# A change to a kernel

A Trainium2 kernel in raw Bass. Each change is traced through the code before it is run; then its result is given, and at the end why.

## The inputs

From the reference program:

~~~python
D_MODEL = 1024
BATCH = 1
SEQ = 128
DEPTH = 2
DEC_BATCH = 1
DEC_SEQ = 512
PAST_LEN = 256
GRID_W = 64
HEAD_DIM = 64
W_A = D_MODEL // 4
W_B = D_MODEL // 2
W_C = D_MODEL - W_A - W_B
H_A = W_A // HEAD_DIM
HD_A = HEAD_DIM
RWKV_DECAY_LORA = 64
RWKV_ICLR_LORA = 64
RWKV_GATE_LORA = 128
DECAY_SCALE = 0.606531
H_B = W_B // HEAD_DIM
DV = HEAD_DIM
DK = HEAD_DIM // 2
ROPE_PAIRS = DK // 4
ROPE_BASE = 10000.0
Q_BLOCK = 128
LRU_BW = HEAD_DIM
LRU_BLOCKS = W_C // LRU_BW
CONV_W = 4
CONV_LEFT = 2
LRU_C = 8.0
PEER_HEADS = 8
PEER_N_KEYS = 128
PEER_TOPK = 16
PEER_DQ = 256
N_EXPERTS = PEER_N_KEYS ** 2
PEER_BLOCK = 128
D_IN = 3 * W_A + 3 * W_B + 2 * W_C
SPLIT_POINTS = (W_A, 2 * W_A, 3 * W_A, 3 * W_A + W_B, 3 * W_A + 2 * W_B, 3 * W_A + 3 * W_B, 3 * W_A + 3 * W_B + W_C)
RMS_EPS = 1e-6
GN_EPS = 64e-5
kernel_name = 'hybrid_diffusion_rwkv7_diffattn_rglru_peer_step'
~~~

The reference program's inputs, by name, type and shape:

~~~text
x_prompt: float32 [1, 128, 1024]
x_sample: float32 [1, 512, 1024]
c: float32 [1, 1024]
cache_k: float32 [1, 2, 8, 256, 64]
cache_v: float32 [1, 2, 8, 256, 64]
state_rwkv: float32 [1, 2, 2, 4, 64, 64]
state_lru: float32 [1, 2, 2, 256]
c_ctx: float32 [1024]
mod_w: float32 [2, 1024, 6144]
mod_b: float32 [2, 6144]
norm1_g: float32 [2, 1024]
norm2_g: float32 [2, 1024]
w_in: float32 [2, 1024, 2816]
w_out: float32 [2, 1024, 1024]
rwkv_w0: float32 [2, 2, 256]
rwkv_wA: float32 [2, 2, 1024, 64]
rwkv_wB: float32 [2, 2, 64, 256]
rwkv_a0: float32 [2, 2, 256]
rwkv_aA: float32 [2, 2, 1024, 64]
rwkv_aB: float32 [2, 2, 64, 256]
rwkv_gA: float32 [2, 1024, 128]
rwkv_gB: float32 [2, 128, 256]
rwkv_kk: float32 [2, 256]
rwkv_ka: float32 [2, 256]
rwkv_rk: float32 [2, 4, 64]
rwkv_ln_g: float32 [2, 256]
diff_lq1: float32 [2, 32]
diff_lk1: float32 [2, 32]
diff_lq2: float32 [2, 32]
diff_lk2: float32 [2, 32]
diff_subln_g: float32 [2, 64]
lru_conv_w: float32 [2, 4, 256]
lru_conv_b: float32 [2, 256]
lru_wa: float32 [2, 2, 4, 64, 64]
lru_ba: float32 [2, 2, 256]
lru_wx: float32 [2, 2, 4, 64, 64]
lru_bx: float32 [2, 2, 256]
lru_lambda: float32 [2, 2, 256]
peer_wq: float32 [2, 1024, 2048]
peer_keys: float32 [2, 8, 2, 128, 128]
peer_u: float32 [2, 16384, 1024]
peer_v: float32 [2, 16384, 1024]
final_norm_g: float32 [1024]
~~~

## The kernel

This version passes the check below. Parts that the changes do not touch are left out, as marked.

~~~python
import itertools
from contextlib import ExitStack
import numpy as np
import concourse.bass as bass
from concourse import mybir
F32 = mybir.dt.float32
# ... lines 7 to 12 stand in the diff
P = 128
D = 1024
DEPTH = 2
NS = 512
NPR = 128
NT = NS + NPR
TILES = NT // P
PAST = 256
GRID_W = 64
KC = D // P
HD = 64
CA = 2
HA = 4
HB = 8
CB = 4
DK = 32
CC = 2
DECAY_SCALE = 0.606531
CH = 64
PH = 8
TOPK = 16
NKEY = 128
# ... lines 35 to 45 left out
for _n, _w in (("ident", P), ("ones", P), ("bones", P), ("iota", P), ("perm", P), ("maskF", P), ("maskB", P),
# ... lines 47 to 58 left out
class Counter:
    def __init__(self, eng, sem):
        self.eng, self.sem, self.n = eng, sem, 0
    def did(self, inst):
        inst.then_inc(self.sem, 1)
        self.n += 1
    def wait(self):
        self.eng.wait_ge(self.sem, self.n)
    def upto(self, n):
        self.eng.wait_ge(self.sem, n)
    def then(self, inst):
        self.did(inst)
        self.wait()
# ... lines 72 to 96 left out
    def sb(self, st, name, shape, dt=F32):
        self.n += 1
        return st.enter_context(self.nc.sbuf_tensor(f"{name}_{self.n}", shape, dt))
class LayerVectors:
# ... lines 101 to 110 left out
    def shifts(self, ve):
# ... lines 112 to 114 left out
        mod_shifts(g, self.c, g.modE[:, bass.ds(self.l * 2 * KC, 2 * KC), :], 0, 2 * KC, (0, "n1", 1))
    def products(self, ve):
        g, c = self.g, self.c
        lq = self.v("lq").rearrange("p (a k) -> p a k", a=4)
        for i in range(2):
            c.then(ve.tensor_tensor(g.tiny[:, 8:8 + DK], lq[:, 2 * i, :], lq[:, 2 * i + 1, :], ALU.mult))
            c.then(ve.tensor_reduce(g.tiny[:, i:i + 1], g.tiny[:, 8:8 + DK], AX.X, ALU.add))
    def exps(self, act):
# ... lines 123 to 126 left out
        nc.scalar.activation(g.nsp2[:, :], self.v("lam"), ACT.Exp, scale=-1.0).then_inc(self.lam_exp, 1)
        act.wait_ge(self.lam_exp, 1)
        nc.scalar.activation(g.nsp[:, :], g.nsp2[:, :], ACT.Ln, bias=1.0).then_inc(self.sp, 1)
    def scalars(self, ve):
        g, c, v = self.g, self.c, self.v
        ve.wait_ge(self.ex, 1)
        c.then(ve.tensor_tensor(g.lam[:, 0:1], g.tiny[:, 2:3], g.tiny[:, 3:4], ALU.subtract))
        c.then(ve.tensor_tensor(g.lam[:, 0:1], g.lam[:, 0:1], v("laminit"), ALU.add))
        c.then(ve.tensor_scalar(g.lam[:, 1:2], g.lam[:, 0:1], -1.0, None, ALU.mult))
        c.then(ve.tensor_scalar(g.lam[:, 2:3], v("laminit"), -1.0, 1.0, ALU.mult, ALU.add))
        c.then(ve.tensor_tensor(g.lam[:, 3:4], g.lam[:, 2:3], v("sub"), ALU.mult))
        c.then(ve.tensor_scalar(g.omka[:, :], v("ka"), -1.0, 1.0, ALU.mult, ALU.add))
        ve.wait_ge(self.sp, 1)
        c.then(ve.tensor_scalar(g.nsp[:, :], g.nsp[:, :], -LRU_C, None, ALU.mult))
# ... lines 141 to 146 left out
def gemm(g, name, weights, n_out, R, SR, rhs, take, source, prefetch=None):
    nc = g.nc
    w_in = [g.sem(f"{name}_w_loaded{i}") for i in range(R)]
    w_hi, w_lo, ready, taken = (g.sem(f"{name}_{x}") for x in ("w_high", "w_low", "sums_ready", "sums_taken"))
    with ExitStack() as st, nc.Block() as block:
        before = source(st)
# ... lines 153 to 165 left out
        def _(act):
            act.sem_inc(ready, SR)
            def high(i, j):
# ... lines 169 to 171 left out
                nc.scalar.activation(hi[:, j % SR, :, :], raw[:, j, :, :], ACT.Copy).then_inc(w_hi, 1)
# ... lines 173 to 182 left out
        def _(pe):
# ... lines 184 to 188 left out
            def column(i, j):
                pe.wait_ge(w_lo, i * R + (j + 1 + R))
                pe.wait_ge(taken, i * R + (j + 1))
# ... lines 192 to 209 left out
        def _(ve):
            ve.sem_inc(taken, R)
            def low(i, j):
# ... lines 213 to 215 left out
                ve.tensor_tensor(lo[:, s, :, :], raw[:, j, :, :], hi[:, s, :, :].bitcast(F32), ALU.subtract).then_inc(w_lo, 1)
            def turn(i, last):
                for j in range(R):
                    ve.wait_ge(ready, i * R + (j + 1 + SR))
                    take(ve, i * R + j, g.ps[:, 2 * j:2 * j + 2, 0:H2]).then_inc(taken, 1)
# ... lines 221 to 235 left out
class Modulation:
    def __init__(self, g, st, weights, out, n, ring, name="mod"):
# ... lines 238 to 242 left out
        self.used, self.row, self.turned, self.taken = (
# ... lines 244 to 261 left out
    def turn(self, pe, i):
        pe.wait_ge(self.row, i + 1)
        if i >= 1:
            pe.wait_ge(self.taken, i)
# ... lines 266 to 269 left out
    def take_row(self, act, i):
# ... lines 271 to 273 left out
        self.g.nc.scalar.activation(self.rows[:, i % 2, :], self.g.ps[:, 5 + i % 2, :], ACT.Copy).then_inc(self.row, 1)
    def take_columns(self, act, i):
        n = MP // P
        act.wait_ge(self.turned, i + 1)
        self.g.nc.scalar.activation(self.out[:, i * n:(i + 1) * n, :], self.g.ps[:, 7, 0:2 * n], ACT.Copy).then_inc(self.taken, 1)
# ... lines 279 to 318 left out
def mod_shifts(g, c, products, first, n, norm):
    v, ve = g.v, c.eng
    c.then(ve.tensor_tensor(g.modT[:, first:first + n, :], products,
                            v("mod_b", first, first + n).unsqueeze(2).broadcast_to([P, n, 2]), ALU.add))
    i, name, part = norm
    c.then(ve.tensor_scalar(g.gain[:, i, :, :], g.modT[:, part * KC:(part + 1) * KC, :], 1.0, None, ALU.add))
    c.then(ve.tensor_tensor(g.gain[:, i, :, :], g.gain[:, i, :, :], v(name).unsqueeze(2).broadcast_to([P, KC, 2]), ALU.mult))
def norm_programs(g, st, name, out, gain, shift, squares, low=None, kept=None, roots=None, chunks=None):
    nc = g.nc
    sq_ready, sum_ready, r_ready, steps = (g.sem(f"{name}_{x}") for x in ("squared", "summed", "root", "steps"))
    log_ready, scaled, normed, lowed = (g.sem(f"{name}_{x}") for x in ("log", "scaled", "normed", "low"))
# ... lines 330 to 335 left out
    def scalar(act):
# ... lines 337 to 339 left out
        nc.scalar.activation(rs[:, 0, :], rs[:, 1, :], ACT.Exp, scale=-0.5).then_inc(r_ready, 1)
        for kc in range(KC):
            act.wait_ge(scaled, kc + 1)
            for c, (a, b) in enumerate(((0, NS), (NS, NT))):
                last = nc.scalar.activation(raw(kc)[:, a:b], raw(kc)[:, a:b], ACT.Identity,
                                            scale=gain(kc, c), bias=shift(kc, c) if shift else 0.0)
            last.then_inc(normed, 1)
            if low is not None:
                act.wait_ge(normed, 2 * kc + 1)
                nc.scalar.activation(out[:, kc, :], raw(kc), ACT.Copy).then_inc(normed, 1)
# ... lines 350 to 355 left out
    def vector(ve):
        c = Counter(ve, steps)
        ve.wait_ge(sum_ready, KC)
        c.did(ve.tensor_scalar(rs[:, 0, :], g.flat[:, 0:NT], 1.0 / D, RMS_EPS, ALU.mult, ALU.add))
        ve.wait_ge(r_ready, 1)
        def lower(kc):
            ve.wait_ge(normed, 2 * kc + 2)
            ve.tensor_tensor(low[:, kc, :], raw(kc), out[:, kc, :].bitcast(F32), ALU.subtract).then_inc(lowed, 1)
        for kc in range(KC):
            if low is not None and kept is None and kc >= 3:
                ve.wait_ge(lowed, kc - 2)
            ve.tensor_tensor(raw(kc), g.xT[:, kc, :], rs[:, 0, :], ALU.mult).then_inc(scaled, 1)
# ... lines 368 to 373 left out
def split_programs(g, name, src, hi, lo):
    nc = g.nc
    high, low = g.sem(f"{name}_high"), g.sem(f"{name}_low")
    def highs(act, chunks):
        for kc in chunks:
            nc.scalar.activation(hi[:, kc, :], src[:, kc, :], ACT.Copy).then_inc(high, 1)
    def lows(ve, chunks):
        for kc in chunks:
            ve.wait_ge(high, kc + 1)
            ve.tensor_tensor(lo[:, kc, :], src[:, kc, :], hi[:, kc, :].bitcast(F32), ALU.subtract).then_inc(low, 1)
    first, rest = range(KC // 2), range(KC // 2, KC)
    return {"scalar_first": lambda act: highs(act, first), "scalar": lambda act: highs(act, rest), "tensor": lambda pe: None,
            "vector_first": lambda ve: lows(ve, first), "vector": lambda ve: lows(ve, rest), "chunk_low": low}
# ... lines 387 to 391 left out
class Recurrence:
# ... lines 393 to 401 left out
        self.last = g.sb(st, "last", [P, 2, CC])
# ... lines 403 to 419 left out
    def convolve(self, ve, k, c):
        w = lambda j: self.g.v("convw", 2 * j + c, 2 * j + c + 1)
        x, o = self.g.proj[:, X0 + c, :], self.xc[c]
        k.then(ve.tensor_scalar(o, x, w(2), self.g.v("convb", c, c + 1), ALU.mult, ALU.add))
        for j in (0, 1, 3):
# ... lines 425 to 431 left out
            k.wait()
# ... lines 433 to 444 left out
    def on_scalar(self, act, column, taken, vectors):
        nc, v = self.g.nc, self.g.v
        sums = self.g.flat[:, 1024 * PROJ_RING:1024 * PROJ_RING + NT]
        if column == 4:
            act.wait_ge(taken, 4)
# ... lines 450 to 459 left out
        for u, first in enumerate(self.GATE_COLUMN):
# ... lines 461 to 468 left out
            if column == first + 1:
# ... lines 470 to 473 left out
                nc.scalar.activation(self.a[u], ga, ACT.Exp, scale=decay).then_inc(self.a_steps, 1)
                nc.scalar.activation(self.h[u], ga, ACT.Tanh, scale=decay).then_inc(self.a_steps, 1)
    def a_steps_of(self, u, root):
        before = [x for x in range(4) if self.GATE_COLUMN[x] + 1 <= self.GATE_COLUMN[u] + (2 if root else 1)]
        roots = [x for x in range(4) if self.GATE_COLUMN[x] + 3 <= self.GATE_COLUMN[u] + (3 if root else 1)]
        return 2 * len(before) + len(roots)
    def on_vector(self, ve, k, column, taken):
        v = self.g.v
        if column in (2, 3):
            ve.wait_ge(taken, column - 1)
            self.convolve(ve, k, column - 2)
        for u, first in enumerate(self.GATE_COLUMN):
# ... lines 486 to 488 left out
            if column == first + 4:
                k.wait()
                ve.wait_ge(self.a_steps, self.a_steps_of(u, True))
                k.then(ve.tensor_tensor(gi, ga, gi, ALU.mult))
# ... lines 493 to 498 left out
                k.wait()
                e = NT - 1 if dr == 0 else NS
                ve.tensor_copy(self.last[:, dr, c:c + 1], h[:, e:e + 1]).then_inc(self.finished, 1)
                if dr:
                    ve.wait_ge(self.gel, c + 1)
                    ve.wait_ge(self.finished, u + 1)
                    k.then(ve.tensor_tensor(h, h, self.h[u - 1], ALU.add))
                    x = self.g.proj[:, G0 + c, :]
                    k.did(ve.tensor_tensor(x, x, h, ALU.mult))
        for u, first in enumerate(self.GATE_COLUMN):
            c, dr = divmod(u, 2)
            ga, gi, a, h = self.ga[u], self.gi[u], self.a[u], self.h[u]
            if column == first + 2:
                ve.wait_ge(self.a_steps, self.a_steps_of(u, False))
                k.then(ve.tensor_tensor(ga, a, a, ALU.mult))
                k.then(ve.scalar_tensor_tensor(h, ga, 1.0, h, ALU.add, ALU.mult))
                ve.tensor_scalar(ga, h, -1.0, None, ALU.mult).then_inc(self.roots_in, 1)
                k.did(ve.tensor_tensor(gi, gi, self.xc[c], ALU.mult))
def proj_stage(g, l):
# ... lines 518 to 520 left out
    w_hi, w_lo, ready, taken, steps = (g.sem(f"proj_{x}") for x in ("w_high", "w_low", "sums_ready", "sums_taken", "lru_steps"))
    vt_ready, vt_taken = g.sem("vtok_ready"), g.sem("vtok_taken")
    loaded, rot, cosd, sind, added = (g.sem(f"rope_{x}") for x in ("consts_loaded", "rotated", "cos_done", "sin_done", "added"))
    with ExitStack() as st, nc.Block() as block:
# ... lines 525 to 551 left out
        def _(pool):
            lru.zero_weights(pool)
            pool.wait_ge(loaded, 32)
            pool.wait_ge(taken, NPROJ)
# ... lines 556 to 573 left out
        def _(act):
            def high(n):
                act.wait_ge(w_in[n % W], 16 * (n // W + 1))
                slot_free(act, n)
                nc.scalar.activation(hi[:, n % W, :, :], raw[:, n % W, :, :], ACT.Copy).then_inc(w_hi, 1)
# ... lines 579 to 584 left out
            for n in range(NPROJ):
                lru.on_scalar(act, n, taken, vectors)
# ... lines 587 to 590 left out
        def _(pe):
# ... lines 592 to 604 left out
            for n in range(R, NPROJ):
                pe.wait_ge(w_lo, n + 1)
                pe.wait_ge(taken, n - R + 1)
# ... lines 608 to 613 left out
            def rotate(c):
                if c == 0:
                    pe.wait_ge(loaded, 32)
                    pe.wait_ge(taken, NPROJ)
# ... lines 618 to 620 left out
            for i in range(NV):
                pe.wait_ge(w_lo, NPROJ + 2 * i + 2)
                at = value_slots(i)[1]
                for t in range(TILES):
                    n = i * TILES + t
                    bank = n % (2 * R)
                    if n < 2 * R:
                        pe.wait_ge(taken, NPROJ - R + bank // 2 + 1)
# ... lines 629 to 638 left out
        def _(ve):
            k = Counter(ve, steps)
            def low(n):
                ve.wait_ge(w_hi, n + 1)
                ve.tensor_tensor(lo[:, n % W, :, :], raw[:, n % W, :, :], hi[:, n % W, :, :].bitcast(F32), ALU.subtract).then_inc(w_lo, 1)
            def rotated(c):
                scale = DK ** -0.5 if Q0 + c < B0 else 1.0
                ve.wait_ge(rot, c + 1)
                ve.scalar_tensor_tensor(tmp[:, 1, c % 2, :], g.ps[:, 2 * R + c % 2, :], scale, cs[:, 1, :], ALU.mult, ALU.mult).then_inc(sind, 1)
                ve.wait_ge(sind, c + 1)
                ve.wait_ge(cosd, c + 1)
                ve.scalar_tensor_tensor(g.proj[:, Q0 + c, 0:NS], tmp[:, 0, c % 2, :], scale, tmp[:, 1, c % 2, :],
# ... lines 651 to 657 left out
            for n in range(NPROJ):
                ve.wait_ge(ready, n + 1)
                if PROJ_ORDER[n] in range(Q0 + 2, X0):
                    k.wait()
                ve.tensor_copy(g.proj[:, PROJ_ORDER[n], :].rearrange("p (h n) -> p h n", n=H2),
                               g.ps[:, 2 * (n % R):2 * (n % R) + 2, 0:H2]).then_inc(taken, 1)
# ... lines 664 to 666 left out
                lru.on_vector(ve, k, n, taken)
            ve.wait_ge(taken, NPROJ)
# ... lines 669 to 684 left out
def rwkv_prepare(g, l, keep, mod):
# ... lines 686 to 691 left out
    with ExitStack() as st, nc.Block() as block:
# ... lines 693 to 742 left out
        def _(act):
            nc.scalar.activation(g.proj[:, LW, :], g.proj[:, LW, :], ACT.Tanh).then_inc(first, 1)
            nc.scalar.activation(g.proj[:, LG, :], g.proj[:, LG, :], ACT.Sigmoid).then_inc(first, 1)
            for c in range(CC):
                nc.scalar.activation(g.outT[:, CA + CB + c, :], g.proj[:, G0 + c, :], ACT.Copy).then_inc(moved, 1)
            act.wait_ge(moved, CC)
            n = 0
            for q, dst, bias in ((0, lw, "w0"), (1, aa, "a0")):
                for i in range(4):
                    act.wait_ge(zs, n + 1)
                    nc.scalar.activation(dst[:, i, :], g.flat[:, 1024 * (n % 2):1024 * (n % 2) + NT], ACT.Sigmoid,
# ... lines 754 to 758 left out
            for c in range(CA):
                act.wait_ge(kk_logs, c + 1)
                nc.scalar.activation(norms[c], squares[c], ACT.Exp, scale=-0.5).then_inc(roots, 1)
            def exponentials(i):
                act.wait_ge(logs, 2 * i + 2)
                nc.scalar.activation(e[:, i % 2, 2, :], e[:, i % 2, 0, :], ACT.Exp, scale=-1.0).then_inc(exps, 1)
# ... lines 765 to 768 left out
            for c in range(CA):
                n = 10 + c
                act.wait_ge(zs, n + 1)
                nc.scalar.activation(gt[:, c, :], g.flat[:, 1024 * (n % 2):1024 * (n % 2) + NT], ACT.Copy).then_inc(z_tk, 1)
# ... lines 773 to 780 left out
        def _(ve):
            k = Counter(ve, kks)
            ve.wait_ge(loaded, 48)
            for c in range(CA):
                k.then(ve.tensor_scalar(kk[:, c, :], g.proj[:, K0 + c, :], v("kk", c, c + 1), None, ALU.mult))
                ve.tensor_tensor(squares[c], kk[:, c, :], kk[:, c, :], ALU.mult).then_inc(sq, 1)
            def log_sums(i):
# ... lines 788 to 795 left out
                ve.tensor_tensor(e[:, i % 2, 1, :], e[:, i % 2, 0, :], lw[:, i, :], ALU.subtract).then_inc(logs, 1)
            def tiled(x):
                return x.rearrange("p (t n) -> p t n", n=P)
            def key_scale(i):
                c, kh = i % CA, g.proj[:, KH0 + i, :]
                k.then(ve.tensor_scalar(kh, aa[:, i, :], v("ka", c, c + 1), g.omka[:, c:c + 1], ALU.mult, ALU.add))
                k.did(ve.tensor_tensor(kh, kh, g.proj[:, K0 + c, :], ALU.mult))
            def key_sums(c):
                n = 8 + c
                ve.wait_ge(zs, n + 1)
                ve.tensor_scalar(norms[c], g.flat[:, 1024 * (n % 2):1024 * (n % 2) + NT], 1e-12, None, ALU.max).then_inc(kk_tk, 1)
# ... lines 807 to 810 left out
            k.then(ve.tensor_scalar(lw[:, :, :], lw[:, :, :], -DECAY_SCALE, None, ALU.mult))
# ... lines 812 to 825 left out
            k.wait()
            bonus(0)
            bonus(1)
            for i in range(4):
# ... lines 830 to 835 left out
                k.wait()
# ... lines 837 to 861 left out
def mix_stage(g, l, keep):
# ... lines 863 to 869 left out
    s_ready, m_ready, e_done, r_ready, scaled = (
# ... lines 871 to 873 left out
    A, B, C, W, S = 0, 1, 2, 3, 4
    OUT = CA * P
    with ExitStack() as st, nc.Block() as block:
# ... lines 877 to 1119 left out
        def _(act):
# ... lines 1121 to 1126 left out
            def scale_second(u):
                act.wait_ge(r_ready, u + 1)
                nc.scalar.activation(flat_probs(u, 1), flat_probs(u, 1), ACT.Copy, scale=sm[:, u % 2, 3:4]).then_inc(scaled, 1)
            def take_turned(u, k):
# ... lines 1131 to 1134 left out
                nc.scalar.activation(pt[:, u % 2, keys], g.ps[:, W, 0:keys.stop - keys.start], ACT.Copy).then_inc(pt_ready, 1)
            def take_keys(n):
                act.wait_ge(bt_ready, n)
                nc.scalar.activation(bt[:, (n - 1) % 2, :, :].rearrange("p i n -> p (i n)"), g.ps[:, (B, C)[n % 2], :], ACT.Copy).then_inc(bt_taken, 1)
            def take(slot, step, name):
                if name.startswith("square"):
                    act.wait_ge(ready, slot + 1)
                    n = int(name[6:])
                    if n == 1:
                        nc.scalar.activation(pw, by_unit(A), ACT.Copy).then_inc(bya, 1)
                        take_keys(2 * step + 2)
                    else:
                        nc.scalar.activation(pwt[:, (n + 1) % 2, :, :], by_unit(C), ACT.Copy).then_inc(bya, 1)
                elif name == "lower":
                    take_keys(2 * step + 1)
                elif name == "inverse":
                    act.wait_ge(tok_ready, step + 1)
                    nc.scalar.activation(tv[:, :, :], g.ps[:, B, :].rearrange("p (i n) -> p i n", i=2), ACT.Copy).then_inc(tok_taken, 1)
# ... lines 1153 to 1168 left out
        def _(ve):
# ... lines 1170 to 1174 left out
            def take(step, name, sums):
# ... lines 1176 to 1206 left out
                else:
# ... lines 1208 to 1213 left out
                    else:
                        o.then(ve.tensor_tensor(szt[:, :, :, :].rearrange("p d c n -> p d (c n)"), sz[:, :, :, :].rearrange("p d c n -> p d (c n)"),
# ... lines 1216 to 1223 left out
                        if i == 1:
                            for dr in range(2):
                                out = g.outT[:, 0:CA, ts[dr] * P:(ts[dr] + 1) * P]
                                o.wait()
# ... lines 1228 to 1234 left out
            def weights(u):
                ve.wait_ge(e_done, 2 * u + 2)
                o.then(ve.reciprocal(sm[:, u % 2, 2:4], sm[:, u % 2, 0:2]))
                ve.tensor_scalar(sm[:, u % 2, 3:4], sm[:, u % 2, 3:4], g.lam[:, 1:2], None, ALU.mult).then_inc(r_ready, 1)
            def combine(u):
                ve.wait_ge(scaled, u + 1)
# ... lines 1241 to 1250 left out
            o.then(ve.memset(g.outT[:, 0:CA, :], 0.0))
# ... lines 1252 to 1276 left out
def mix_finish(g, l, keep):
    nc, v = g.nc, g.v
    ar, gt, pc = keep
    sq, sums, taken, logs, roots, bonus, steps, late = (
        g.sem(f"tail_{x}") for x in ("squared", "summed", "taken", "logs", "roots", "bonus_in", "steps", "mod_late_steps"))
    MEANS, SQUARES, BONUS = 0, CA, CA + CB + CA
    with ExitStack() as st, nc.Block() as block:
# ... lines 1284 to 1286 left out
        flat = lambda n: g.flat[:, 1024 * (n % 2):1024 * (n % 2) + NT]
# ... lines 1288 to 1291 left out
        def _(pe):
            def sum_heads(n, src):
                if n >= 2:
                    pe.wait_ge(taken, n - 1)
# ... lines 1296 to 1309 left out
        def _(act):
            for c in range(CB):
                nc.scalar.activation(s[:, c, :], g.outT[:, CA + c, :], ACT.Square).then_inc(sq, 1)
            for c in range(CA):
                act.wait_ge(taken, MEANS + c + 1)
                nc.scalar.activation(s[:, CB + c, :], g.outT[:, c, :], ACT.Square).then_inc(sq, 1)
            for c in range(CB + CA):
                act.wait_ge(taken, SQUARES + c + 1)
                nc.scalar.activation(s[:, c, :], s[:, c, :], ACT.Ln).then_inc(logs, 1)
            for c in range(CB + CA):
                act.wait_ge(logs, c + 1)
                nc.scalar.activation(s[:, c, :], s[:, c, :], ACT.Exp, scale=-0.5).then_inc(roots, 1)
# ... lines 1322 to 1324 left out
        def _(ve):
            k = Counter(ve, steps)
            for c in range(CA):
                ve.wait_ge(sums, MEANS + c + 1)
                ve.scalar_tensor_tensor(g.outT[:, c, :], flat(MEANS + c), -1.0 / HD, g.outT[:, c, :], ALU.mult, ALU.add).then_inc(taken, 1)
# ... lines 1330 to 1332 left out
            for c in range(CB + CA):
                ve.wait_ge(sums, SQUARES + c + 1)
                ve.tensor_scalar(s[:, c, :], flat(SQUARES + c), 1.0 / HD, SUB_EPS if c < CB else GN_EPS, ALU.mult, ALU.add).then_inc(taken, 1)
            for c in range(CA):
                ve.wait_ge(sums, BONUS + c + 1)
                ve.tensor_tensor(bo[:, c, :], flat(BONUS + c), g.proj[:, V0 + c, :], ALU.mult).then_inc(taken, 1)
# ... lines 1339 to 1342 left out
            ve.wait_ge(taken, BONUS + CA)
# ... lines 1344 to 1346 left out
            k.wait()
            for c in range(CA):
                k.did(ve.tensor_tensor(g.outT[:, c, :], g.outT[:, c, :], bo[:, c, :], ALU.add))
            k.wait()
            for c in range(CA):
                k.did(ve.tensor_tensor(g.outT[:, c, :], g.outT[:, c, :], gt[:, c, :], ALU.mult))
            ve.wait_ge(mod.taken, mod.n)
            mod_shifts(g, Counter(ve, late), g.modL[:, :, :], 2 * KC, 4 * KC, (1, "n2", 4))
def residual_take(g, part):
    def take(ve, oc, sums):
        for a, b in ((0, H2), (H2, NS), (NS, NT)):
            c, h = int(a >= NS), a // H2
            x = g.xT[:, bass.ds(oc, 1), a:b]
            i = ve.scalar_tensor_tensor(x, sums[:, h:h + 1, a - h * H2:b - h * H2], g.modT[:, bass.ds(part * KC + oc, 1), c], x,
# ... lines 1361 to 1366 left out
SPARSE = 2
ND = NT - SPARSE * P
ORDER = [TILES - 1, TILES - 2, *range(TILES - SPARSE)]
class HiddenAhead:
    def __init__(self, g, st, l, x):
        self.g, self.l, self.x = g, l, x
        self.u = g.sb(st, "u", [P, U_RING, KC, P])
        self.hh = g.sb(st, "hh", [P, 2, ND])
# ... lines 1375 to 1381 left out
    def products(self, pe, slot, bank, chunks):
        for kc in chunks:
            mm = pe.matmul(self.g.ps[:, bank, 0:ND], self.u[:, slot, kc, :], self.x[:, kc, 0:ND], start=(kc == 0), stop=(kc == KC - 1))
# ... lines 1385 to 1390 left out
    def gelu(self, act, n, slot):
        act.wait_ge(self.h_ready, n + 1)
        return self.g.nc.scalar.activation(self.hh[:, slot, :], self.g.ps[:, slot, 0:ND], ACT.Gelu)
# ... lines 1394 to 1397 left out
    def spill(self, sync, n, slot):
        sync.wait_ge(self.h_taken, n + 1)
        sync.dma_start(self.g.dram["hidden"][:, bass.ds(n, 1), :], self.hh[:, slot, :].unsqueeze(1)).then_inc(self.spilled[slot], 16)
class Gathered:
# ... lines 1402 to 1407 left out
    def row_numbers(self, ve, k, x, first, second, base):
        k.then(ve.scalar_tensor_tensor(self.act[x][:, :], first, float(NKEY), second, ALU.mult, ALU.add))
        k.then(ve.tensor_scalar(self.rows[x][:, :], self.act[x][:, :], base, None, ALU.add))
    def gather(self, pool, table, x, slot, to):
        rows = bass.IndirectOffsetOnAxis(self.rows[x][:, slot:slot + 1], 0)
# ... lines 1413 to 1444 left out
def select_stage(g, l, h, v16, i16, sel, hid, own):
# ... lines 1446 to 1448 left out
    ready, taken = g.sem("query_sums_ready"), g.sem("query_columns_taken")
# ... lines 1450 to 1464 left out
    with ExitStack() as st, nc.Block() as block:
        norm = norm_programs(g, st, "norm2", h, lambda kc, c: g.gain[:, 1, kc, c:c + 1],
                             lambda kc, c: g.modT[:, 3 * KC + kc, c:c + 1], h, roots=sel[:, 0:2, :])
# ... lines 1468 to 1470 left out
        s = g.sb(st, "s", [P, S_RING, TILES - 1, NKEY])
        s2 = g.sb(st, "s2", [P, 2, TILES - 1, NKEY])
        cand = g.sb(st, "cand", [P, PH, NKEY])
        c2 = g.sb(st, "cand_rest", [P, PH, NKEY])
# ... lines 1475 to 1513 left out
        def _(pe):
# ... lines 1515 to 1517 left out
            def column(i):
                pe.wait_ge(w_in[i % Q_RING], 16 * (i // Q_RING + 1))
                pe.wait_ge(taken, i - 1)
# ... lines 1521 to 1523 left out
            def scores(i):
                if i == 0:
                    pe.wait_ge(keys_loaded, 16)
                pe.wait_ge(taken, i + 1)
# ... lines 1528 to 1540 left out
            def tokens_first(x):
# ... lines 1542 to 1544 left out
                for kc in range(KC):
                    mm = pe.transpose(g.flat[:, at + kc * P:at + (kc + 1) * P], hid.x[:, kc, ORDER[x] * P:(ORDER[x] + 1) * P], g.ident)
# ... lines 1547 to 1568 left out
        def _(act):
            def take(i):
# ... lines 1571 to 1573 left out
                nc.scalar.activation(q[:, i % 2, 0:width(i)], g.ps[:, SUMS + i % 2, 0:width(i)], ACT.Copy).then_inc(taken, 1)
            def scores(i):
# ... lines 1576 to 1578 left out
                nc.scalar.activation(s[:, i % S_RING, 0:len(tiles_of(i)), :], g.ps[:, SCORES, 0:width(i)], ACT.Copy).then_inc(sc_taken, 1)
            norm["scalar_first"](act)
            norm["scalar"](act)
            for what, i in order:
# ... lines 1583 to 1588 left out
                elif what == "tokens":
                    act.wait_ge(turned_h, i + 1)
                    nc.scalar.activation(own.acc[:, i, :], g.flat[:, 512 * TOKENS:512 * TOKENS + D], ACT.Copy).then_inc(tok_ready, 1)
                elif what == "turn":
                    act.wait_ge(tr, i - SPARSE + 1)
                    nc.scalar.activation(sel[:, :, ORDER[i] * P:(ORDER[i] + 1) * P], g.ps[:, TURNED, 0:3 * P], ACT.Copy).then_inc(tr_tk, 1)
# ... lines 1595 to 1598 left out
        def _(ve):
# ... lines 1600 to 1634 left out
            def top16(values, scratch, best, index, dots):
# ... lines 1636 to 1638 left out
                k.wait()
# ... lines 1640 to 1643 left out
                k.wait()
# ... lines 1645 to 1647 left out
                k.wait()
# ... lines 1649 to 1651 left out
                k.wait()
            def select(t, dots):
# ... lines 1654 to 1666 left out
                k.wait()
# ... lines 1668 to 1674 left out
                ve.tensor_tensor(res[:, 2, :, :], top[:, :, :], top[:, :, 0:1].broadcast_to([P, PH, TOPK]), ALU.subtract).then_inc(dif, 1)
                k.wait()
# ... lines 1677 to 1679 left out
                k.wait()
                k.did(ve.tensor_tensor(late[:, 0, :, :], late[:, 1, :, :], hif[:, 1, :, :], ALU.mult))
                k.did(ve.scalar_tensor_tensor(late[:, 2, :, :], hif[:, 1, :, :], -7.0, late[:, 1, :, :], ALU.add, ALU.mult))
                k.wait()
                k.did(ve.tensor_tensor(ranks[:, 0, :, :].rearrange("p k h -> p h k"), hif[:, 0, :, :], late[:, 2, :, :], ALU.add))
                k.did(ve.tensor_tensor(ranks[:, 1, :, :].rearrange("p k h -> p h k"), hif[:, 1, :, :], late[:, 0, :, :], ALU.subtract))
                dots(1)
                k.wait()
# ... lines 1688 to 1693 left out
                k.wait()
# ... lines 1695 to 1698 left out
                k.wait()
                for n in (TOPK // 2, TOPK // 4, TOPK // 8):
# ... lines 1701 to 1703 left out
                    k.wait()
# ... lines 1705 to 1710 left out
                k.wait()
                k.then(ve.reciprocal(sm[:, 1, :], sm[:, 0, :]))
                each = sm[:, 1, :].unsqueeze(2).broadcast_to([P, PH, TOPK])
                if t < SPARSE:
                    flat = [res[:, c, :, :].rearrange("p h k -> p (h k)") for c in range(2)]
                    own.row_numbers(ve, k, t, *flat, g.v("rows"))
                    ve.sem_inc(listed, 1)
                    k.then(ve.tensor_tensor(own.share[t][:, :].rearrange("p (h k) -> p h k", h=PH), res[:, 2, :, :], each, ALU.mult))
                ve.tensor_tensor(res[:, 2, :, :], res[:, 2, :, :], each, ALU.mult).then_inc(out_ready, 1)
            k.did(ve.tensor_copy(iota16[:, :, :, :].rearrange("p m k h -> p m (k h)"),
                                 g.iota[:, 0:TOPK].unsqueeze(2).broadcast_to([P, TOPK, TOPK * PH])))
# ... lines 1722 to 1728 left out
            k.wait()
            select(0, dots_from(0, 0))
            ve.wait_ge(tok_ready, SPARSE)
            dots = dots_from(0, in_columns)
            for i in range(NC, 2 * NC):
                best(i)
                dots(1)
                if i > NC:
                    last(i - 1)
                dots(DOTS_A_COLUMN // 2 - 1)
                second(i)
                dots(DOTS_A_COLUMN // 2)
            last(2 * NC - 1)
            k.wait()
            for t in range(1, TILES):
                select(t, dots_from(in_columns + sum(DOTS_IN_TILE[:t]), DOTS_IN_TILE[t]))
GT_N = 32
TG = ND // GT_N
GB = 4
NG = NKEY // GB
# ... lines 1749 to 1756 stand in the diff
PER_TURN = ROWS * GB // NKEY
LEAD = 13
EARLY = 10
def row_of(m):
    if m < DOTS:
        return divmod(DOTS_AHEAD + m, P)
    m -= DOTS
    if m < LEAD:
        return 0, m
    if m < 2 * P - LEAD:
        half, x = divmod(m - LEAD, 2)
        return x, half + LEAD * (1 - x)
    return 1, m - P
def row_before(m):
    return max([DOTS - 1] + [n for n in range(max(DOTS, m - LEAD - 2), m) if row_of(n)[0] == row_of(m)[0]])
class HeadStart:
    def __init__(self, g, st, l, own):
        self.g, self.l, self.own = g, l, own
        self.v = g.sb(st, "v", [P, 2, D])
        self.ring = g.sb(st, "ring", [P, RING, D])
        self.v_in = [g.sem(f"v_loaded{i}") for i in range(2)]
        self.row_in = [g.sem(f"row_gathered{i}") for i in range(RING)]
        g.gathers += self.row_in
        self.tables = g.dram["peer_u_rows"], g.dram["peer_v"].rearrange("l i (j d) -> (l i j) d", d=D)
    def gather(self, pool, m):
        self.own.gather(pool, self.tables[m >= DOTS], *row_of(m), self.ring[:, m % RING, :]).then_inc(self.row_in[m % RING], 16)
    def load_v(self, sync, i, j):
        sync.dma_start(self.v[:, j % 2, :], self.g.dram["peer_v"][self.l, :, bass.ds((i * GB + j) * D, D)]).then_inc(self.v_in[j % 2], 16)
def gates_stage(g, l, sel, hid, store, head):
    nc, d = g.nc, g.dram
    b_ready, a_ready, mm_ready, taken = (g.sem(f"gate_{x}") for x in ("b_onehots", "a_onehots", "products", "taken"))
# ... lines 1788 to 1799 stand in the diff
            with eng.Fori(0, TG // U_RING - 1) as i:
                for q in range(U_RING):
                    body(i * U_RING + q, q, i, False)
            for q in range(U_RING):
                body(TG - U_RING + q, q, TG // U_RING - 1, True)
        @block.vector
# ... lines 1806 to 1817 stand in the diff
                keys = iota[:, :, :].unsqueeze(1).broadcast_to(dims)
                def col(j, o):
                    duos = s16[:, j, bass.ds(t * GT_N + o * OCT, OCT)].rearrange("p (d n) -> p d n", n=DUO)
                    return duos.unsqueeze(2).broadcast_to(dims)
                for o in range(NO):
                    ve.wait_ge(mm_ready, t * NO + (o + 1))
                    ve.tensor_tensor(ea[:, o % 2, :, :, :], keys, col(0, o), ALU.is_equal).then_inc(a_eq, 1)
                    ve.tensor_tensor(ob[:, o % 2, :, :, :], keys, col(1, o), ALU.is_equal).then_inc(b_ready, 1)
                    ve.wait_ge(a_eq, t * NO + (o + 1))
                    for part in range(PARTS - 1):
                        ve.tensor_tensor(oa[:, o % 2, part, :, :, :], ea[:, o % 2, :, :, :], col(2 + part, o), ALU.mult)
                    n = (OCT - BY_SCALAR) // DUO
                    done = ve.tensor_tensor(oa[:, o % 2, PARTS - 1, 0:n, :, :], ea[:, o % 2, 0:n, :, :], col(1 + PARTS, o)[:, 0:n], ALU.mult)
                    done.then_inc(a_ready, 1)
            turns(ve, tile)
        @block.tensor
        def _(pe):
            def tile(t, q, i, last):
                n, slot = t + (N0 + 1), (q + 1) % U_RING
                for o in range(NO):
# ... lines 1838 to 1840 left out
                    pe.wait_ge(taken, t * NO + (o + 1))
                    for m in range(OCT):
                        at = (4 + m // 4, (m % 4) * P)
                        d, e = divmod(m, DUO)
                        for part in reversed(range(PARTS)):
                            mm = pe.matmul(g.ps[:, at[0], at[1]:at[1] + P], oa[:, o % 2, part, d, :, e], ob[:, o % 2, d, :, e],
                                           start=(part == PARTS - 1), stop=(part == 0))
                    mm.then_inc(mm_ready, 1)
                    if not (last and q == U_RING - 1):
                        if o == 0:
                            pe.wait_ge(hid.u_in[slot], (i + (N0 // U_RING + 1 + (q + 1) // U_RING)) * 16)
                            pe.wait_ge(hid.h_taken, n - 1)
                        half = hid.products(pe, slot, slot % 2, range(o * KC // NO, (o + 1) * KC // NO))
                        if o == NO - 1:
                            half.then_inc(hid.h_ready, 1)
            hid.hidden(pe, N0, N0 // U_RING + 1)
            turns(pe, tile)
        @block.scalar
        def _(act):
            act.sem_inc(taken, 1)
            act.sem_inc(store[0], 16)
            act.sem_inc(store[1], 16)
            def weighted(t, o):
# ... lines 1864 to 1870 stand in the diff
                b, pairs = q % 2, i * (U_RING // 2) + q // 2
                hid.gelu_to_spill(act, t + N0, b, pairs + N0 // 2)
                act.wait_ge(store[b], pairs * 16 + 16)
                for o in range(NO):
                    if o + 1 < NO:
                        weighted(t, o + 1)
                    elif not (last and q == U_RING - 1):
# ... lines 1878 to 1884 stand in the diff
        def _(sync):
            def tile(t, q, i, last):
                if not (last and q >= 2):
                    hid.load(sync, t + (N0 + U_RING), q)
                hid.spill(sync, t + N0, q % 2)
                sync.wait_ge(taken, t * NO + (NO + 1))
                sync.dma_start(d["gates"][:, :, bass.ds(t, 1), :],
                               stage[:, q % 2, :, :].rearrange("p (g b) n -> p g (b n)", b=GB).unsqueeze(2)).then_inc(store[q % 2], 16)
            for j in range(2):
                head.load_v(sync, 0, j)
            turns(sync, tile)
        @block.gpsimd
        def _(pool):
            for m in range(RING):
                head.gather(pool, m)
def experts_stage(g, l, hid, gates_stored, own, sel, head):
    nc, d = g.nc, g.dram
    YN = 2 * (ND // P)
    Y0 = 2
    v_in, v, row_in, ring = head.v_in, head.v, head.row_in, head.ring
# ... lines 1905 to 1911 left out
    with ExitStack() as st, nc.Block() as block:
        gw = sel[:, :, :].rearrange("p a n -> p (a n)")[:, 0:TG * GB * GT_N].rearrange("p (t b n) -> p t b n", t=TG, b=GB)
        x2 = [g.sb(st, f"x{x}", [P, KC, ND], F32R) for x in ("hi", "lo")]
        u2 = [g.sb(st, f"u{x}", [P, 2, KC, P], F32R) for x in ("hi", "lo")]
        v2 = [g.sb(st, f"v{x}", [P, GB, D], F32R) for x in ("hi", "lo")]
        w2 = [g.sb(st, f"w{x}", [P, GB, ND], F32R) for x in ("hi", "lo")]
        ha = hid.u[:, 2, :, :].rearrange("p c n -> p (c n)")[:, 0:2 * ND].rearrange("p (b n) -> p b n", n=ND)
# ... lines 1919 to 1931 left out
        def _(sync):
# ... lines 1933 to 1935 left out
            def load_gates(i):
                sync.dma_start(gw[:, :, :, :].rearrange("p t b n -> p (t b n)"),
                               d["gates"][:, bass.ds(i, 1), :, :].rearrange("p g t m -> p (g t m)")).then_inc(g_in, 16)
            def load_spilled(i, b):
                sync.dma_start(ha[:, b, :], d["hidden"][:, bass.ds(i * 2 + b, 1), :].rearrange("p o n -> p (o n)")).then_inc(s_in[b], 16)
# ... lines 1941 to 1968 left out
        def _(pe):
            def hidden(i, b):
                pe.wait_ge(u_lo, i * 2 + (b + 1))
                pe.wait_ge(hid.h_taken, i * 2 + (AHEAD + b - 1))
                for kc in range(KC):
                    mm = split3(pe, g.ps[:, b, 0:ND], [x[:, b, kc, :] for x in u2], [x[:, kc, :] for x in x2],
# ... lines 1975 to 1995 left out
        def _(act):
            def x_high(half):
                kc = slice(half * KC // 2, (half + 1) * KC // 2)
                nc.scalar.activation(x2[0][:, kc, :], hid.x[:, kc, 0:ND], ACT.Copy).then_inc(x_hi, 1)
            def u_high(i, b, first=False):
# ... lines 2001 to 2003 left out
                nc.scalar.activation(u2[0][:, b, :, :], hid.u[:, b, :, :], ACT.Copy).then_inc(u_hi, 1)
            def v_high(i, j):
                act.wait_ge(v_in[j % 2], i * 32 + 16 * (j // 2 + 1))
                act.wait_ge(added, i * GB + (j + 1))
                nc.scalar.activation(v2[0][:, j, :], v[:, j % 2, :], ACT.Copy).then_inc(v_hi, 1)
            def w_high(i, j):
                act.wait_ge(weighed, i * GB + (j + 1))
                h = (ha if j < 2 else hh)[:, j % 2, :]
                nc.scalar.activation(w2[0][:, j, :], h, ACT.Copy).then_inc(w_hi, 1)
# ... lines 2013 to 2048 left out
        def _(ve):
            def x_low(half):
                kc = slice(half * KC // 2, (half + 1) * KC // 2)
                ve.wait_ge(x_hi, half + 1)
                ve.tensor_tensor(x2[1][:, kc, :], hid.x[:, kc, 0:ND], x2[0][:, kc, :].bitcast(F32), ALU.subtract).then_inc(x_lo, 1)
            def u_low(i, b):
                ve.wait_ge(u_hi, i * 2 + (b + 1))
                ve.tensor_tensor(u2[1][:, b, :, :], hid.u[:, b, :, :], u2[0][:, b, :, :].bitcast(F32), ALU.subtract).then_inc(u_lo, 1)
            def v_low(i, j):
                ve.wait_ge(v_hi, i * GB + (j + 1))
                ve.tensor_tensor(v2[1][:, j, :], v[:, j % 2, :], v2[0][:, j, :].bitcast(F32), ALU.subtract).then_inc(v_lo, 1)
            def weigh(i, j):
# ... lines 2061 to 2065 left out
                h = (ha if j < 2 else hh)[:, j % 2, :].rearrange("p (t n) -> p t n", n=GT_N)
                ve.tensor_tensor(h, gw[:, :, j, :], h, ALU.mult).then_inc(weighed, 1)
            def w_low(i, j):
                ve.wait_ge(w_hi, i * GB + (j + 1))
                h = (ha if j < 2 else hh)[:, j % 2, :]
                ve.tensor_tensor(w2[1][:, j, :], h, w2[0][:, j, :].bitcast(F32), ALU.subtract).then_inc(w_lo, 1)
# ... lines 2072 to 2147 left out
def fold_stage(g, acc):
# ... lines 2149 to 2151 left out
    with ExitStack() as st, nc.Block() as block:
        y = g.sb(st, "y", [P, TILES - SPARSE, D])
        @block.scalar
        def _(act):
            for t in range(TILES - SPARSE):
                nc.scalar.activation(y[:, t, :], g.flat[:, 1024 * (t + 1):1024 * (t + 2)], ACT.Copy).then_inc(moved, 1)
        @block.tensor
        def _(pe):
            for n, t in enumerate(tiles):
# ... lines 2161 to 2164 left out
                for kc in range(KC):
                    at = 1024 * (n % 4) + kc * P
                    src = (y[:, t, :] if t < TILES - SPARSE else acc[:, ORDER.index(t), :])[:, kc * P:(kc + 1) * P]
                    mm = pe.transpose(g.flat[:, at:at + P], src, g.ident)
                mm.then_inc(tr, 1)
        @block.vector
        def _(ve):
            for n, t in enumerate(tiles):
                ve.wait_ge(tr, n + 1)
                c = int(t == TILES - 1)
                for kc in range(KC):
                    at = 1024 * (n % 4) + kc * P
                    x = g.xT[:, kc, t * P:(t + 1) * P]
                    i = ve.scalar_tensor_tensor(x, g.flat[:, at:at + P], g.modT[:, 5 * KC + kc, c:c + 1], x, ALU.mult, ALU.add)
                i.then_inc(tk, 1)
def build(nc, dram):
    ctx = ExitStack()
    with ctx:
        g = Program(nc, ctx, dram)
        g.ps = ctx.enter_context(nc.psum_tensor("ps", [P, 8, 512], F32))
        g.flat = g.ps[:, :, :].rearrange("p b n -> p (b n)")
        g.xT = g.sb(ctx, "xT", [P, KC, NT])
        g.keep = g.sb(ctx, "keep", [P, NKEEP])
        g.ident, g.ones, g.bones, g.iota = (g.keep[:, i * P:(i + 1) * P] for i in range(4))
# ... lines 2189 to 2205 left out
        with nc.Fori(0, DEPTH) as l:
# ... lines 2207 to 2229 left out
            with ExitStack() as s1:
# ... lines 2231 to 2233 left out
                sel = g.sb(s1, "sel", [P, 3, NT])
                with ExitStack() as s3:
                    v16 = g.sb(s3, "v16", [P, TILES, 2 * PH, TOPK])
                    i16 = g.sb(s3, "i16", [P, TILES, 2 * PH, TOPK], U32)
                    select_stage(g, l, h, v16, i16, sel, hid, own)
                gates_stored = [g.sem(f"gate_stored{i}") for i in range(2)]
                head = HeadStart(g, s1, l, own)
                gates_stage(g, l, sel, hid, gates_stored, head)
                experts_stage(g, l, hid, gates_stored, own, sel, head)
# ... lines 2243 to 2260 left out
def constants():
# ... lines 2262 to 2275 left out
    parts = {
        "ident": np.eye(P), "ones": np.ones((P, P)), "bones": same, "iota": np.broadcast_to(i, (P, P)), "perm": perm,
# ... lines 2278 to 2284 left out
def kernel(**inputs):
# ... lines 2286 to 2299 left out
    cols = {
# ... lines 2301 to 2310 left out
        "rows": np.broadcast_to(np.arange(L, dtype=np.float32)[:, None, None] * NKEY * NKEY, (L, P, 1)),
# ... lines 2312 to 2316 left out
    arrays = {
# ... lines 2318 to 2333 left out
        "peer_keys": w["peer_keys"].reshape(L, 2 * PH, NKEY, P).transpose(0, 3, 1, 2),
        "peer_u": w["peer_u"].reshape(L, NKEY, NKEY, KC, P).transpose(0, 2, 4, 3, 1)[:, blocks],
        "peer_v": w["peer_v"].reshape(L, NKEY, NKEY * D),
        "peer_u_rows": w["peer_u"].reshape(L * NKEY * NKEY, D),
# ... lines 2338 to 2347 left out
    dram["gates"] = nc.dram_tensor("gates", (P, NG, TG, GB * GT_N), F32, kind="Internal").ap()
    dram["hidden"] = nc.dram_tensor("hidden", (P, AHEAD, ND), F32, kind="Internal").ap()
# ... lines 2350 to 2359 left out
~~~

## The check

Each version is built for the chip and then run in the instruction-level simulator with its race detector on. The run must end, and the outputs must be finite and agree with the reference within bounds. A version can fail by a data race, a semaphore race, a deadlock, NaN or inf, wrong values, a read of memory that it has not written, or a refusal by the build. The simulator fills memory that was never written with NaN and refuses most reads of bytes that still belong to an earlier tile.

## Change 1, to the kernel above

~~~diff
--- before.py
+++ after.py
@@ -7,6 +7,7 @@
 U32 = mybir.dt.uint32
 F32R = mybir.dt.float32r
 BF16 = mybir.dt.bfloat16
+F16 = mybir.dt.float16
 ALU = mybir.AluOpType
 ACT = mybir.ActivationFunctionType
 AX = mybir.AxisListType
@@ -1749,8 +1750,9 @@
 H2 = NT // 2
 OCT = 16
 DUO = 2
-PARTS = 3
-BY_SCALAR = 8
+PARTS = 2
+BY_SCALAR = 4
+SHARE_SCALE = 2.0 ** 15
 RING = 8
 DOTS = SPARSE * P - DOTS_AHEAD
 ROWS = DOTS + SPARSE * P
@@ -1788,12 +1790,13 @@
     a_eq, a_act, steps = g.sem("gate_a_equal"), g.sem("gate_a_by_scalar"), g.sem("gate_steps")
     N0 = IN_SELECT
     with ExitStack() as st, nc.Block() as block:
-        iota = g.sb(st, "iota_tokens", [P, NKEY, DUO], BF16)
-        s16 = g.sb(st, "sel16", [P, 2 + PARTS, ND], BF16)
-        rest = g.sb(st, "rest", [P, 2, ND])
-        ea = g.sb(st, "ea", [P, 2, OCT // DUO, NKEY, DUO], BF16)
-        oa = g.sb(st, "oa", [P, 2, PARTS, OCT // DUO, NKEY, DUO], BF16)
-        ob = g.sb(st, "ob", [P, 2, OCT // DUO, NKEY, DUO], BF16)
+        iota = g.sb(st, "iota_tokens", [P, NKEY, DUO], F16)
+        s16 = g.sb(st, "sel16", [P, 2 + PARTS, ND], F16)
+        scaled = g.sb(st, "scaled", [P, ND])
+        rest = g.sb(st, "rest", [P, ND])
+        ea = g.sb(st, "ea", [P, 2, OCT // DUO, NKEY, DUO], F16)
+        oa = g.sb(st, "oa", [P, 2, PARTS, OCT // DUO, NKEY, DUO], F16)
+        ob = g.sb(st, "ob", [P, 2, OCT // DUO, NKEY, DUO], F16)
         stage = g.sb(st, "stage", [P, 2, NKEY, GT_N])
         NO = GT_N // OCT
         def turns(eng, body):
@@ -1806,12 +1809,11 @@
         def _(ve):
             k = Counter(ve, steps)
             k.did(ve.tensor_copy(iota[:, :, :], g.iota.unsqueeze(2).broadcast_to([P, NKEY, DUO])))
-            k.did(ve.tensor_copy(s16[:, 0:3, :], sel[:, :, 0:ND]))
-            k.wait()
-            for i in range(1, PARTS):
-                last = sel[:, 2, 0:ND] if i == 1 else rest[:, 0, :]
-                k.then(ve.tensor_tensor(rest[:, i - 1, :], last, s16[:, 1 + i, :], ALU.subtract))
-                k.then(ve.tensor_copy(s16[:, 2 + i, :], rest[:, i - 1, :]))
+            k.did(ve.tensor_copy(s16[:, 0:2, :], sel[:, 0:2, 0:ND]))
+            k.then(ve.tensor_scalar(scaled[:, :], sel[:, 2, 0:ND], SHARE_SCALE, None, ALU.mult))
+            k.then(ve.tensor_copy(s16[:, 2, :], scaled[:, :]))
+            k.then(ve.tensor_tensor(rest[:, :], scaled[:, :], s16[:, 2, :], ALU.subtract))
+            k.then(ve.tensor_copy(s16[:, 3, :], rest[:, :]))
             ve.sem_inc(mm_ready, 2)
             def tile(t, q, i, last):
                 dims = [P, OCT // DUO, NKEY, DUO]
@@ -1864,7 +1866,7 @@
                 act.wait_ge(a_eq, t * NO + (o + 1))
                 for m in range(OCT - BY_SCALAR, OCT):
                     d, e = divmod(m, DUO)
-                    w = rest[:, PARTS - 2, bass.ds(t * GT_N + (o * OCT + m), 1)]
+                    w = rest[:, bass.ds(t * GT_N + (o * OCT + m), 1)]
                     done = nc.scalar.activation(oa[:, o % 2, PARTS - 1, d, :, e], ea[:, o % 2, d, :, e], ACT.Copy, scale=w)
                 done.then_inc(a_act, 1)
             def tile(t, q, i, last):
@@ -1878,7 +1880,8 @@
                         weighted(t + 1, 0)
                     act.wait_ge(mm_ready, t * NO + (o + 3))
                     nc.scalar.activation(stage[:, b, :, o * OCT:(o + 1) * OCT],
-                                         g.flat[:, OCT * P:2 * OCT * P].rearrange("p (n b) -> p b n", n=OCT), ACT.Copy).then_inc(taken, 1)
+                                         g.flat[:, OCT * P:2 * OCT * P].rearrange("p (n b) -> p b n", n=OCT), ACT.Copy,
+                                         scale=1.0 / SHARE_SCALE).then_inc(taken, 1)
             weighted(0, 0)
             turns(act, tile)
         @block.sync
~~~

### Trace

1. The hunks, in order.
   - Line 10: adds `F16 = mybir.dt.float16`.
   - Constants: `PARTS` 3 to 2, `BY_SCALAR` 8 to 4, new `SHARE_SCALE = 2.0 ** 15`.
   - Buffers of `gates_stage`: `iota`, `s16`, `ea`, `oa`, `ob` go from BF16 to F16; `s16` has 4 planes, `oa` has 2 parts; `scaled` [P, 384] is new; `rest` loses its plane dimension.
   - Vector prologue: planes 0 and 1 of `s16` are copied from `sel`; plane 2 is the rounded scaled share; plane 3 is the rounded remainder. Semaphore `gate_steps`.
   - Scalar `weighted`: `rest` is indexed by column only.
   - Scalar evacuation of PSUM banks 4 to 7 into `stage`: a scale of 2^-15 is added; semaphore `taken`.

2. Do the plane indices agree with `PARTS = 2`? `s16` has planes 0..3. `col(0, o)` and `col(1, o)` are the two keys. `for part in range(PARTS - 1)` runs once, with `col(2 + part, o)`, plane 2, into `oa` part 0. The closing instruction takes `col(1 + PARTS, o)`, plane 3, into `oa` part 1. Plane 4 is never asked for. Every plane has a writer: `s16[:, 0:2, :]`, `s16[:, 2, :]`, `s16[:, 3, :]`. Closed by these three writes.

3. Does the split of columns still cover all 16? In `weighted`, m runs 12, 13, 14, 15, giving d, e = (6,0), (6,1), (7,0), (7,1). The vector side has `n = (OCT - BY_SCALAR) // DUO` = 12 // 2 = 6, so d = 0..5 of part 1. Part 0 is written whole, d = 0..7, by the vector engine. The union for part 1 is d = 0..7 with no overlap. The matmuls read m = 0..15 for both parts, all written.

4. Is the accumulation group right with two parts? `reversed(range(PARTS))` gives part 1 with `start=True` and part 0 with `stop=True`. Each m has its own 128 columns at bank 4 + m // 4, offset (m % 4) * 128. Groups in one bank run one after another, each complete before the next start. The Trainium skill says a start clears the bits of the whole bank and not the data; an already closed group is not added to again, so its values stay. Both operands are F16, the output is F32 in `g.ps`. No low-precision accumulation arises.

5. The prologue counts. `k` begins at 0. The iota copy makes 1, the `s16[:, 0:2, :]` copy makes 2, both without a wait. `k.then` on `scaled` makes 3 and waits for 3. The copy to plane 2 follows, count 4 and a wait. The subtraction reads `scaled` and plane 2, both waited for, count 5 and a wait. The copy to plane 3 reads `rest`, count 6 and a wait. The removed `k.wait()` covered iota and the early planes; does anything read them unwaited? The first reader is `is_equal` inside `tile`, after the wait for 6. All increments come from one engine under one counter. Closed. `ve.sem_inc(mm_ready, 2)` remains after them, as before.

6. Does the scalar engine read `rest` after it is written? `weighted(0, 0)` begins with `act.wait_ge(a_eq, t * NO + (o + 1))`, which is 1. The first `a_eq` increment comes from the first `is_equal`, issued after the prologue wait for 6, which includes the write of `rest` at 5. No later line printed writes `rest`. The columns are t * 32 + o * 16 + m; for t = 11, o = 1, m = 15 this is 352 + 31 = 383, the last column of 384.

7. Can ring slots of `ea`, `oa`, `ob` be overwritten early, with fewer scalar instructions? NO = 2 and the slot is o % 2. At t = 0, o = 0 the vector waits for `mm_ready` 1, met by the initial 2. At t = 1, o = 0 it waits for 3, which is the initial 2 plus the first finished group. The middle trip t = 5, o = 1 waits for 12, that is 10 finished groups, the last being t = 4, o = 1, the same slot. At t = 11, o = 1 it waits for 24, 22 groups, ending with t = 10, o = 1. The scalar reader of `ea` increments `a_act` once per `weighted`, after its last of four activations; its count does not depend on `BY_SCALAR`. The tensor waits at lines 1838 to 1840 are left out, and the diff does not touch them. The vector's `a_ready` is likewise one increment per o, on its final instruction. The in-order vector queue places part 0 before it, and the Trainium skill's vector page describes a strict FIFO with a pipeline drain between operations. It also warns that a drain alone is no data fence for a same-engine reader. The part 0 write is [8, 128, 2] and the part 1 write that signals is [6, 128, 2], still 1536 elements long and a whole later instruction, so the signal comes long after the part 0 tail. What changed is its length from 1024 to 1536 elements, which does not weaken this.

8. Does F16 overflow? The share is the exponential of `top - top[0]` multiplied by the reciprocal of its sum, so at most 1 up to rounding. Scaled, it is at most about 32768, below 65504. The remainder is at most about 16. The products of a one-hot 1 and these are the same numbers. PSUM receives F32 sums; an expert chosen by all eight heads gives at most 262144. No inf.

9. Is the precision enough? The high part keeps 11 bits and the remainder another 11, about 22 bits relative for ordinary shares, against 24 before. For small values the F16 subnormal step is 2^-24; the rounding error of 2^-25 divided by 2^15 is about 1e-12 absolute. Even with a flush below 2^-14, the loss would be 2^-29, about 2e-9. Both are far below what a share matters. Keys are integers 0..127, exact in F16, so `is_equal` still matches.

10. Is the scaling undone exactly once, on all paths? Part 0 comes from `scaled`. Part 1 comes from `rest`, made from `scaled`, on both the vector path and the scalar path. The evacuation divides by 2^15, a power of two, so exactly. The `gates` tensor written from `stage` therefore has its old units, and the weighing in `experts_stage` needs no change. `own.share` for the sparse tiles is formed in `select_stage` and never passes through here.

11. Operand rules and space. `tensor_tensor` with one F32 and one F16 input mirrors the mixed subtraction, and the vector engine computes in fp32. The `ACT.Copy` scale pointer is a [P, 1] F32 slice in SBUF, the evacuation scale an immediate; a scale is part of ACTIVATE. `oa` falls from 24576 to 16384 bytes per partition; `s16`, `scaled` and `rest` together take 6144 against 6912. Memory shrinks. `scaled` shadows no name in the printed lines of this stage.

12. Weighing. Indices, counts, range and units all close. The riskiest new access is the scalar engine's read of the flattened `rest`, closed by `act.wait_ge(a_eq, t * NO + (o + 1))` behind the `k.then` that wrote it. The numeric risk, F16 overflow of a share, is closed by the bound of 32768. The left-out tensor waits are the only unseen part, and their counts are unaffected. The forecast is that the version will pass.

Verdict before the run: it passes the check (chance of passing: 93 in 100).

### Result

The version failed with a data race.

~~~text
RaceCondition: Single-core race (core 0)
WRITE(ulo_115) without proper synchronization with prior op READ(stage_111) that updates gate_stored0 to 112, but this WRITE only waited on gate_stored0 >= 96 since its last clear or decrement (8 increments before that are not counted). The prior op is SDMA packets on HWDGE queue of SP (qSPDynamicHW) engines 0,1,2,3,4,5,6,7,8,9,10,11,12,13,14,15 (#265 on engine 0).
Prior Instruction I-13585 :  SP DMACopy wait:S[gate_taken]>=23 out=[dt.float32@gates_set+1280:[[1536, 4096], [1, 1], [1, 128]]] in=[dt.float32@stage_111_set:[[8192, 128], [128, 32], [1, 128]]] queue=qSPDynamicHW mode=Copy oob_is_err=True cce_op=AluOpType.bypass single_packet=False ant_dge_precooked=False  update:S[gate_stored0]+=16
Current Instruction I-15806 : DVE TensorTensor wait:S[exp_u_high]>=2 out=[dt.float32r@ulo_115_set+1024:[[2048, 128], [1, 1024]]] in=[dt.float32@u_71_set+1024:[[4096, 128], [1, 1024]], dt.float32@uhi_114_set+1024:[[2048, 128], [1, 1024]]] op=AluOpType.subtract  update:S[exp_u_low]++1
~~~

## Trying a fix

The subtraction in `u_low` writes the second half of `ulo_115` while the last even-slot DMA may still read `stage_111`. That store raises `gate_stored0` to 112; the writer is covered only to 96, which matches the scalar wait before reusing slot 0 at t = 10. Summing the printed buffers from one base, the change moves `stage` from byte 48384 to 39424 per partition. If the expert buffers share that base, `ulo` spans 32768 to 40960 and now reaches `stage`; before, it ended below. The shrunken buffers set it off, chiefly `oa`. This repair waits for both final counts, 16 + 6 * 16 = 112, before the reuse. Slot 1 has the same gap under `v2`. Waiting at the scalar program's end also covers `vhi`, and through `u_hi` and `v_hi` both vector subtractions.

~~~diff
--- before.py
+++ after.py
@@ -1885,4 +1885,6 @@
             weighted(0, 0)
             turns(act, tile)
+            for b in range(2):
+                act.wait_ge(store[b], (TG // 2 + 1) * 16)
         @block.sync
         def _(sync):
~~~

Each slot gets six stores after its initial 16, so both waits can reach 112, and none of those stores needs anything from the scalar engine after its last `taken`. The scalar program then precedes every `u_hi` and `v_hi`, hence the writes of `ulo` and `v2`. No memory moves. The remaining risk is another overlap from the new layout or a numeric fault that the race hid; both weigh little. Chance of passing: 90 in 100.

The patched version passed the check.

The run confirms that waiting for 112 on both slots is enough for this check; the patched version was not run on a chip. It cures the fault, since the scalar engine's later writes, and the `ulo` and `vlo` writes behind them, now follow the last stores. It gives up the overlap of those stores with `x_high`. That slot 1 "has the same gap under `v2`" guesses at left-out lines; no message reports it. By the same sums `v2` lay over both slots before the change too, and that version passed, so the wait on slot 1 is not shown to be needed.

## Why change 1 failed

The rule that decides the case is that a write onto a DMA's source must be ordered after the DMA's read of it. Here the count that shows the last even-slot store complete is 112 on `gate_stored0`, and the write had waited only for 96, the count of the stores before it; the Trainium skill's DMA page says that only a DMA's full increment means that all its data has landed.

Before the change, `u_low` needed no wait for the stores, because the layout alone kept `ulo` clear of `stage`. On a chip, a late store could send `ulo` values into `gates`. No wait found by the check orders the pair, though the timing may often hide it.

The trace in hindsight. Step 11 failed. It added up the right numbers, 24576 to 16384 and 6912 to 6144, then ended with "Memory shrinks." It assumed that less space can do no harm, and never asked which address `stage` took or which buffers of the next stage reuse it. The printed list `x2`, `u2`, `v2`, `w2` was enough to ask. Step 12 repeated the omission by calling the left-out tensor waits the only unseen part.

Step 7 credits the vector page with the strict FIFO, which the tensor and PSUM pages state. Its argument that part 0 is finished because part 1 is long is an inference about timing; the message reports no fault there, and the patched version passed with those lines as they were.

To carry over. When buffers in one scope change size, even downward, recompute the address of every later buffer that a DMA may still read or write when the scope ends. Compare it with the next scope's buffers: where the two overlap and either access is a write, something must order the later access after the DMA's, as a wait for its full completion count does.
